# Up-projection matmuls of the MLP regrouped to work on two column blocks at a time

A Trainium2 kernel in Tile, reviewed for correctness before it was run.

## The reference

~~~python
import math
import jax, jax.numpy as jnp
from jax import lax
import numpy as np
D_MODEL = 1024
BATCH = 1
SEQ = 256
DEPTH = 1
HEAD_DIM = 64
N_HEADS = D_MODEL // HEAD_DIM
N_HEADS_A = N_HEADS // 2
N_HEADS_B = N_HEADS - N_HEADS_A
WIDTH_A = N_HEADS_A * HEAD_DIM
WIDTH_B = N_HEADS_B * HEAD_DIM
DILATED_PAIRS = ((128, 1), (512, 4), (2048, 16))
MOBA_BLOCK = 256
MOBA_TOPK = 3
MOBA_QUERY_CHUNK = 16
D_FF = 4 * D_MODEL
PLE_DIM = 256
EPS = 1e-6
kernel_name = 'hybrid_dilated_moba_block'
def alibi_slopes(n):
    return jnp.asarray(np.array([2.0 ** (-8.0 * (i + 1) / n) for i in range(n)], dtype=np.float32))
def rmsnorm(x, g):
    xf = x.astype(jnp.float32)
    y = xf * lax.rsqrt(jnp.mean(xf * xf, axis=-1, keepdims=True) + EPS)
    return (y * g.astype(jnp.float32)).astype(x.dtype)
def dilated_branch(q, k, v, slopes, window, dilation):
    b, h, s, hd = q.shape
    nk = window // dilation
    c = nk
    span = dilation * c
    s_pad = -(-s // span) * span
    L = s_pad // dilation
    nc = L // c
    def to_sub(t):
        t = jnp.pad(t, ((0, 0), (0, 0), (0, s_pad - s), (0, 0))).reshape(b, h, L, dilation, hd)
        return jnp.swapaxes(t, 2, 3).reshape(b, h, dilation, nc, c, hd)
    def with_prev(t):
        prev = jnp.pad(t[:, :, :, :-1], ((0, 0), (0, 0), (0, 0), (1, 0), (0, 0), (0, 0)))
        return jnp.concatenate([prev, t], axis=4)
    qs, ks, vs = to_sub(q), to_sub(k), to_sub(v)
    kk, vv = with_prev(ks), with_prev(vs)
    scores = jnp.einsum('bhrnqd,bhrnkd->bhrnqk', qs, kk,
                        preferred_element_type=jnp.float32) * (hd ** -0.5)
    qi = jnp.arange(c)[:, None]
    ki = jnp.arange(2 * c)[None, :]
    m = c + qi - ki
    key_sub = jnp.arange(nc)[:, None, None] * c + ki[None] - c
    valid = (m >= 0) & (m <= nk) & (key_sub >= 0)
    bias = -slopes[None, :, None, None, None, None] * (m * dilation).astype(jnp.float32)
    scores = jnp.where(valid, scores + bias, -jnp.inf)
    lse = jax.nn.logsumexp(scores, axis=-1)
    probs = jnp.exp(scores - lse[..., None])
    out = jnp.einsum('bhrnqk,bhrnkd->bhrnqd', probs, vv, preferred_element_type=jnp.float32)
    def from_sub(t):
        rest = t.shape[5:]
        t = jnp.swapaxes(t.reshape((b, h, dilation, L) + rest), 2, 3)
        return t.reshape((b, h, s_pad) + rest)[:, :, :s]
    return from_sub(out), from_sub(lse)
def dilated_mixture(q, k, v, slopes):
    outs, lses = [], []
    for window, dilation in DILATED_PAIRS:
        o, l = dilated_branch(q, k, v, slopes, window, dilation)
        outs.append(o)
        lses.append(l)
    w = jax.nn.softmax(jnp.stack(lses, 0), axis=0)
    return jnp.sum(w[..., None] * jnp.stack(outs, 0), axis=0)
def moba_attention(q, k, v, slopes):
    b, h, s, hd = q.shape
    bs = MOBA_BLOCK
    s_pad = -(-s // bs) * bs
    nblk = s_pad // bs
    pad = ((0, 0), (0, 0), (0, s_pad - s), (0, 0))
    q, k, v = jnp.pad(q, pad), jnp.pad(k, pad), jnp.pad(v, pad)
    kb = k.reshape(b, h, nblk, bs, hd)
    vb = v.reshape(b, h, nblk, bs, hd)
    kmean = jnp.mean(kb.astype(jnp.float32), axis=3)
    pos = jnp.arange(s_pad)
    own = pos // bs
    gate = jnp.einsum('bhsd,bhnd->bhsn', q.astype(jnp.float32), kmean)
    past = jnp.arange(nblk)[None, :] < own[:, None]
    gate = jnp.where(past, gate, -jnp.inf)
    ksel = min(MOBA_TOPK, nblk)
    _, top_idx = lax.top_k(gate, ksel)
    top_valid = top_idx < own[:, None]
    own_b = jnp.broadcast_to(own[None, None, :, None], (b, h, s_pad, 1)).astype(top_idx.dtype)
    sel = jnp.concatenate([top_idx, own_b], axis=-1)
    sel_valid = jnp.concatenate([top_valid, jnp.ones((b, h, s_pad, 1), dtype=bool)], axis=-1)
    nsel = ksel + 1
    qc = MOBA_QUERY_CHUNK
    nq = s_pad // qc
    scale = hd ** -0.5
    bi = jnp.arange(b)[:, None, None, None]
    hi = jnp.arange(h)[None, :, None, None]
    def chunkify(t):
        t = t.reshape((b, h, nq, qc) + t.shape[3:])
        return jnp.moveaxis(t, 2, 0)
    def step(args):
        q_c, sel_c, val_c, pos_c = args
        kg = kb[bi, hi, sel_c]
        vg = vb[bi, hi, sel_c]
        sc = jnp.einsum('bhqd,bhqjkd->bhqjk', q_c, kg,
                        preferred_element_type=jnp.float32) * scale
        key_pos = sel_c[..., None] * bs + jnp.arange(bs)
        dist = pos_c[None, None, :, None, None] - key_pos
        mask = val_c[..., None] & (dist >= 0)
        sc = jnp.where(mask, sc - slopes[None, :, None, None, None] * dist.astype(jnp.float32), -jnp.inf)
        pr = jax.nn.softmax(sc.reshape(b, h, qc, nsel * bs), axis=-1).reshape(b, h, qc, nsel, bs)
        return jnp.einsum('bhqjk,bhqjkd->bhqd', pr, vg, preferred_element_type=jnp.float32)
    out = lax.map(step, (chunkify(q), chunkify(sel), chunkify(sel_valid), pos.reshape(nq, qc)))
    out = jnp.moveaxis(out, 0, 2).reshape(b, h, s_pad, hd)
    return out[:, :, :s]
def split_heads(t, nh):
    b, s, _ = t.shape
    t = t.reshape(b, s, 3, nh, HEAD_DIM).transpose(2, 0, 3, 1, 4)
    return t[0], t[1], t[2]
def merge_heads(t):
    b, h, s, hd = t.shape
    return t.transpose(0, 2, 1, 3).reshape(b, s, h * hd)
def setup_inputs(seed: int = 0) -> dict:
    key = jax.random.key(seed)
    ks = jax.random.split(key, 16)
    f32 = jnp.float32
    def nrm(k, shape, fan_in):
        return jax.random.normal(k, shape, f32) * fan_in ** -0.5
    def gain(k, shape):
        return 1.0 + 0.02 * jax.random.normal(k, shape, f32)
    return {
        'x': jax.random.normal(ks[0], (BATCH, SEQ, D_MODEL), f32),
        'p': jax.random.normal(ks[1], (DEPTH, BATCH, SEQ, PLE_DIM), f32),
        'g_attn': gain(ks[2], (DEPTH, D_MODEL)),
        'w_in': nrm(ks[3], (DEPTH, D_MODEL, 3 * D_MODEL), D_MODEL),
        'g_out_a': gain(ks[4], (DEPTH, WIDTH_A)),
        'g_out_b': gain(ks[5], (DEPTH, WIDTH_B)),
        'w_out': nrm(ks[6], (DEPTH, D_MODEL, D_MODEL), D_MODEL),
        'g_mlp': gain(ks[7], (DEPTH, D_MODEL)),
        'w_up': nrm(ks[8], (DEPTH, D_MODEL, D_FF), D_MODEL),
        'w_down': nrm(ks[9], (DEPTH, D_FF, D_MODEL), D_FF),
        'g_ple': gain(ks[10], (DEPTH, D_MODEL)),
        'w_ple_gate': nrm(ks[11], (DEPTH, D_MODEL, D_MODEL), D_MODEL),
        'b_ple_gate': 0.02 * jax.random.normal(ks[12], (DEPTH, D_MODEL), f32),
        'w_ple_proj': nrm(ks[13], (DEPTH, PLE_DIM, D_MODEL), PLE_DIM),
        'g_final': gain(ks[14], (D_MODEL,)),
    }
def reference(x, p, g_attn, w_in, g_out_a, g_out_b, w_out, g_mlp, w_up, w_down,
              g_ple, w_ple_gate, b_ple_gate, w_ple_proj, g_final):
    slopes = alibi_slopes(N_HEADS)
    slopes_a = slopes[0::2]
    slopes_b = slopes[1::2]
    h = x
    for i in range(DEPTH):
        hn = rmsnorm(h, g_attn[i])
        qkv = hn @ w_in[i]
        qa, ka, va = split_heads(qkv[..., :3 * WIDTH_A], N_HEADS_A)
        qb, kb, vb = split_heads(qkv[..., 3 * WIDTH_A:], N_HEADS_B)
        ya = rmsnorm(merge_heads(dilated_mixture(qa, ka, va, slopes_a)), g_out_a[i])
        yb = rmsnorm(merge_heads(moba_attention(qb, kb, vb, slopes_b)), g_out_b[i])
        y = jnp.concatenate([ya, yb], axis=-1).astype(h.dtype) @ w_out[i]
        h = h + y
        hn = rmsnorm(h, g_mlp[i])
        h = h + jnp.square(jax.nn.relu(hn @ w_up[i])) @ w_down[i]
        gate = jax.nn.sigmoid(rmsnorm(h, g_ple[i]) @ w_ple_gate[i] + b_ple_gate[i])
        h = h + gate * (p[i] @ w_ple_proj[i])
    return rmsnorm(h, g_final)
_first_inputs = setup_inputs
def setup_inputs(seed=0):
    import zlib
    import numpy as np
    out = dict(_first_inputs(seed))
    spreads = {}
    factors = {'g_attn': 2.684,
     'g_out_a': 5.787,
     'g_out_b': 5.429,
     'g_mlp': 3.915,
     'g_ple': 8.0,
     'b_ple_gate': 8.0,
     'g_final': 2.894}
    for name, (base, spread) in spreads.items():
        noise = np.random.default_rng([zlib.crc32(name.encode()), seed]).standard_normal(out[name].shape)
        drawn = base * np.exp(spread * noise) if base else spread * noise
        out[name] = __import__('jax').numpy.asarray(drawn.astype(out[name].dtype))
    for name, factor in factors.items():
        out[name] = (out[name] * factor).astype(out[name].dtype)
    return out
_narrow_inputs = setup_inputs
def setup_inputs(seed=0):
    out = dict(_narrow_inputs(seed))
    wider = {'g_out_a': 3.97, 'g_out_b': 4.04, 'g_ple': 12.0, 'b_ple_gate': 12.0, 'g_final': 3.25}
    for name, times in wider.items():
        mean = out[name].mean()
        out[name] = (mean + times * (out[name] - mean)).astype(out[name].dtype)
    return out
_drawn_inputs = setup_inputs
def setup_inputs(seed=0):
    import zlib
    import numpy as np
    out = dict(_drawn_inputs(seed))
    spreads = {}
    factors = {}
    for name, (base, spread) in spreads.items():
        noise = np.random.default_rng([zlib.crc32(name.encode()), seed]).standard_normal(out[name].shape)
        drawn = base * np.exp(spread * noise) if base else spread * noise
        out[name] = __import__('jax').numpy.asarray(drawn.astype(out[name].dtype))
    for name, factor in factors.items():
        out[name] = (out[name] * factor).astype(out[name].dtype)
    return out
~~~

## The kernel before

This version passed the check below.

~~~python
import math
from contextlib import ExitStack
import numpy as np
import concourse.bass as bass
import concourse.tile as tile
from concourse import mybir
from concourse._compat import with_exitstack
F32 = mybir.dt.float32
F32R = mybir.dt.float32r
BF16 = mybir.dt.bfloat16
AF = mybir.ActivationFunctionType
ALU = mybir.AluOpType
PSUM = bass.MemoryType.PSUM
P = 128
S = 256
DM = 1024
KT = DM // P
HD = 64
NH = 16
NPAIR = 4
DFF = 4096
EPS = 1e-6
BIG = 1e30
SLOPES = [float(np.float32(2.0 ** (-8.0 * (i + 1) / NH))) for i in range(NH)]
WARM = 30
@with_exitstack
def block_kernel(ctx: ExitStack, tc: tile.TileContext, a: dict):
    nc = tc.nc
    outer = ctx.enter_context(tc.tile_pool(name="outer", bufs=1))
    wraw = ctx.enter_context(tc.tile_pool(name="wraw", bufs=4))
    wspl = ctx.enter_context(tc.tile_pool(name="wspl", bufs=4))
    psum = ctx.enter_context(tc.tile_pool(name="psum", bufs=8, space=PSUM))
    n_ps = [0]
    def bank():
        n_ps[0] += 1
        return psum.tile([P, 512], F32, tag="ps", name=f"ps{n_ps[0]}")
    head = outer.tile([P, 4 * KT + S], F32, name="head")
    gv = head[:, : 4 * KT].rearrange("p (g k) -> p g k", k=KT)
    class Slab:
        def __init__(self, src, nk, g=None, k0=0, n=2):
            self.src, self.nk, self.cols, self.g, self.k0 = src, nk, 2048 // nk, g, k0
            self.n = n if g is None else nk
        def load(self):
            self.raw = wraw.tile([P, self.nk, self.cols], F32, tag="raw", name="raw")
            nc.sync.dma_start(self.raw, self.src)
        def halves(self, i, part=slice(0, 1)):
            def both():
                if i == 0 and not part.start:
                    self.hi = wspl.tile([P, self.nk, self.cols], F32R, tag="hi", name="hi")
                    self.lo = wspl.tile([P, self.nk, self.cols], F32R, tag="lo", name="lo")
                w = 2048 // self.n
                sl = slice(int((i + part.start) * w), int((i + part.stop) * w))
                return [t.rearrange("p k c -> p (k c)")[:, sl] for t in (self.raw, self.hi, self.lo)]
            made = {}
            sc = gv[:, self.g, self.k0 + i : self.k0 + i + 1] if self.g is not None else None
            def hi():
                made["t"] = r, h, l = both()
                if sc is None:
                    nc.scalar.activation(h, r, AF.Copy)
                else:
                    nc.scalar.activation(h, r, AF.Copy, scale=sc)
            def lo():
                r, h, l = made["t"]
                if sc is None:
                    nc.vector.tensor_tensor(l, r, h.bitcast(F32), op=ALU.subtract)
                else:
                    nc.vector.scalar_tensor_tensor(
                        l, r, sc, h.bitcast(F32), op0=ALU.mult, op1=ALU.subtract)
            return hi, lo
        def pieces(self):
            def piece(h):
                return lambda: [f() for f in h]
            return [piece(self.halves(i)) for i in range(self.n)]
    class Unit:
        def __init__(self, slabs, steps, inserts=None, n=None, cost=None):
            self.slabs, self.steps, self.inserts, self.n, self.cost = slabs, steps, inserts or {}, n, cost
    clock = [0.0]
    events = []
    def at(t, f, cost=0.0):
        events.append((t, len(events), f, cost))
    def within(dt, f, cost=0.0):
        at(clock[0] + dt, f, cost)
    def run_events(until):
        while True:
            due = [e for e in events if e[2] is not None and e[0] <= min(until, clock[0])]
            if not due:
                return
            e = min(due, key=lambda e: e[:2])
            events[e[1]] = (e[0], e[1], None, 0.0)
            e[2]()
            clock[0] += e[3]
    later = []
    def defer(n, f):
        later.append([n, f])
    def tick():
        for e in list(later):
            e[0] -= 1
            if e[0] <= 0:
                later.remove(e)
                e[1]()
    def run_units(units):
        with tc.manual_schedule(engines=ORDERED):
            first_loads()
            first_splits()
            for i, u in enumerate(units[:7]):
                for s in units[i + 2].slabs:
                    s.load()
                for f in u.inserts.get(0, []):
                    f()
                if i:
                    t, d = clock[0], u.n * u.cost
                    pieces = [(s, p) for s in units[i + 1].slabs for p in range(s.n)]
                    for n, (s, p) in enumerate(pieces):
                        hi, lo = s.halves(p)
                        dt = d * (n / len(pieces) if i > 1 else 0.35 + 0.65 * n / len(pieces))
                        at(t + dt, hi)
                        at(t + dt + 1.1, lo)
                for j, step in enumerate(u.steps()):
                    if i:
                        clock[0] += u.cost
                        run_events(1e9)
                    for f in u.inserts.get(j + 1, []):
                        f()
            while any(e[2] for e in events):
                clock[0] = min(e[0] for e in events if e[2])
                run_events(1e9)
        for i, u in list(enumerate(units))[7:]:
            for s in units[i + 2].slabs if i + 2 < len(units) else []:
                s.load()
            todo = [p for s in (units[i + 1].slabs if i + 1 < len(units) else []) for p in s.pieces()]
            made = 0
            ins = dict(u.inserts)
            for f in ins.pop(0, []):
                f()
            for j, step in enumerate(u.steps()):
                want = min(len(todo), math.ceil(len(todo) * (j + 1) / (0.8 * u.n)))
                while made < want:
                    todo[made]()
                    made += 1
                with tc.issue_after(last_mm[0].ins):
                    for f in ins.pop(j + 1, []):
                        f()
                    tick()
            for j in sorted(ins):
                for f in ins[j]:
                    f()
            while made < len(todo):
                todo[made]()
                made += 1
    ORDERED = {mybir.EngineType.PE, mybir.EngineType.DVE, mybir.EngineType.Activation, mybir.EngineType.Pool}
    def first_splits():
        for k in range(KT):
            if k in (0, 1, 2, 4):
                x_split(k, k + (1 if k < 2 else 2))
            sv, sq = (slabs_in[u][k // 4] for u in range(2))
            for part in (slice(0, 0.5), slice(0.5, 1)) if k == 0 else [slice(0, 1)]:
                for f in sv.halves(k % 4, part):
                    f()
            for f in sq.halves(k % 4):
                f()
            if k == 4:
                x_split(6, 8)
            if k:
                x_squares({1: range(2), 2: range(2, 4), 4: range(4, 8)}.get(k, ()))
    def mm3(ps, lhs, rhs, start, stop):
        nc.tensor.matmul(ps, lhs[0], rhs[0], start=start, stop=False)
        nc.tensor.matmul(ps, lhs[0], rhs[1], start=False, stop=False)
        last_mm[0] = nc.tensor.matmul(ps, lhs[1], rhs[0], start=False, stop=stop)
    last_mm = [None]
    warm = outer.tile([P, P], BF16, name="warm")
    nc.vector.memset(warm, 0.0)
    wps = bank()
    for _ in range(WARM):
        nc.tensor.matmul(wps[:, :P], warm, warm, start=True, stop=True)
    def act_pair(name):
        both = outer.tile([P, KT, 2, S], F32R, tag="aT", name=name)
        return both[:, :, 0], both[:, :, 1], both.rearrange("p k h s -> p k (h s)")
    h_sb = outer.tile([P, 2, DM], F32, name="h_sb")
    stat = outer.tile([P, 64], F32, name="stat")
    mhalf = outer.tile([P, 2], F32, name="mhalf")
    nc.vector.memset(mhalf, -0.5)
    n_stat = [0]
    def st(n=1):
        c = n_stat[0]
        n_stat[0] += n
        return stat[:, c : c + n]
    def rstd_of(sums, n, width):
        ms, r = st(n), st(n)
        nc.vector.tensor_scalar(ms, sums, 1.0 / width, EPS, op0=ALU.mult, op1=ALU.add)
        nc.gpsimd.tensor_tensor(r, ms, mhalf[:, :n], op=ALU.pow)
        return r
    attn_pool = tc.tile_pool(name="attn", bufs=1)
    ap = attn_pool.__enter__()
    win = a["w_in"]
    slabs_in = [[Slab(win[u, :, 4 * i : 4 * i + 4], 4, n=4 if u < 2 else 2) for i in range(2)]
                for u in range(6)]
    xT = ap.tile([P, KT, S], F32, tag="xy", name="xT")
    aT = act_pair("x")
    x_rows = lambda k0, k1: xT[:, k0:k1] if k0 else head[:, 4 * KT :].unsqueeze(1)
    for s in slabs_in[0] + slabs_in[1]:
        s.raw = wraw.tile([P, 4, 512], F32, tag="raw", name="raw")
        s.load = lambda: None
    nc.scalar.copy(stat[:, 63:], mhalf[:, :1])
    nc.sync.dma_start(head, a["head"])
    halves = [slice(0, 256), slice(256, 512)]
    def block_load(u, k0, k1, col=slice(0, 512)):
        s, r = slabs_in[u][k0 // 4], slice(k0 % 4, (k1 - 1) % 4 + 1)
        nc.sync.dma_start(s.raw[:, r, col], s.src[:, r, col])
    def x_load(k0, k1):
        nc.sync.dma_start(xT[:, k0:k1], a["xT"][:, k0:k1])
    for col in halves:
        block_load(0, 0, 1, col)
    block_load(1, 0, 1)
    x_load(1, 2)
    for u in range(2):
        block_load(u, 1, 2)
    x_load(2, 4)
    for k in (2, 3):
        for u in range(2):
            block_load(u, k, k + 1)
    x_load(4, 8)
    for k in (4, 6):
        for u in range(2):
            block_load(u, k, k + 2)
    def x_split(k0, k1):
        for k in range(k0, k1):
            x, g, hi, lo = x_rows(k, k + 1)[:, 0], gv[:, 0, k : k + 1], aT[0][:, k], aT[1][:, k]
            nc.scalar.activation(hi, x, AF.Copy, scale=g)
            nc.vector.scalar_tensor_tensor(lo, x, g, hi.bitcast(F32), op0=ALU.mult, op1=ALU.subtract)
    consts = ap.tile([P, 3 * S], F32, name="consts")
    ident = outer.tile([P, P], F32, name="ident")
    dist_a, logc, dist_b = (consts[:, i * S : (i + 1) * S] for i in range(3))
    def first_loads():
        nc.sync.dma_start(ident, a["consts"][:, 3 * S :])
        slabs_in[2][0].load()
        nc.sync.dma_start(consts[:, : 2 * S], a["consts"][:, : 2 * S])
        slabs_in[2][1].load()
    def late_loads():
        nc.sync.dma_start(consts[:, 2 * S :], a["consts"][:, 2 * S : 3 * S])
        nc.sync.dma_start(h_sb, a["x"])
    ones = outer.tile([P, P], F32, name="ones")
    nc.vector.memset(ones, 1.0)
    rb = ap.tile([P, 2 * S], F32, name="rb")
    xr = {}
    xsq = ap.tile([P, S], F32, name="xsq")
    def x_squares(ks):
        for k in ks:
            x = x_rows(k, k + 1)[:, 0]
            if k == 0:
                nc.scalar.activation(xsq, x, AF.Square)
            else:
                sq = ap.tile([P, S], F32, tag="sq", name="sq", bufs=2)
                nc.scalar.activation(sq, x, AF.Square)
                nc.vector.tensor_tensor(xsq, xsq, sq, op=ALU.add)
    def sum_tokens(sums):
        ps = bank()
        for t in range(2):
            nc.tensor.matmul(ps[:, t : t + 1], sums[:, t * P : (t + 1) * P], ones[:, :1], start=True, stop=True)
        return ps[:, :2]
    def x_stats():
        xr["r"] = rstd_of(sum_tokens(xsq), 2, DM)
    def x_diag():
        diag = ap.tile([P, 2, P], F32, name="diag")
        for t in range(2):
            nc.vector.tensor_scalar(diag[:, t], ident, xr["r"][:, t : t + 1], None, op0=ALU.mult)
        xr["diag"] = diag
    def x_bcast():
        ps = bank()
        for t in range(2):
            nc.tensor.matmul(ps[:, t * P : (t + 1) * P], ones, xr["diag"][:, t], start=True, stop=True)
        nc.vector.tensor_copy(rb[:, :S], ps[:, :S])
        nc.scalar.mul(rb[:, S:], ps[:, :S], -(HD ** -0.5))
    pr = {}
    vt = {}
    yT = [[ap.tile([P, NPAIR, S], F32R, name=f"y0{n}") for n in ("hi", "lo")]]
    ysum = [ap.tile([P, S], F32, name=f"ysum{g}") for g in range(2)]
    def evac_qk(g, j, ps):
        d = pr[g, j] = {}
        def mult():
            d["raw"] = ap.tile([P, 2 * S], F32, tag="qk", name="qk", bufs=2)
            nc.vector.tensor_tensor(d["raw"], ps, rb, op=ALU.mult)
        def hi():
            d["hi"] = ap.tile([P, 2 * S], F32R, tag="qkhi", name="qkhi", bufs=3)
            nc.scalar.activation(d["hi"], d["raw"], AF.Copy)
        def lo():
            d["lo"] = ap.tile([P, 2 * S], F32R, tag="qklo", name="qklo", bufs=3)
            nc.vector.tensor_tensor(d["lo"], d["raw"], d["hi"].bitcast(F32), op=ALU.subtract)
            d["q"], d["k"] = ([t[:, i * S : (i + 1) * S] for t in (d["hi"], d["lo"])] for i in range(2))
        t = clock[0]
        n = NPAIR * g + j
        dt = 0.1 if n != 1 else 2.6
        at(t + dt, mult)
        at(t + dt + 0.7, hi)
        at(t + dt + 1.4, lo)
        at(max(t + dt + 3.2, 3.4 + 8.4 * n), lambda: block(n))
    def block(n):
        for f, m, cost in ((values, n - 2, 0.8), (turn, n - 1, 0.65), (scores, n, 0.75)):
            if 0 <= m < 2 * NPAIR and (f is not values or m < 2 * NPAIR - 1):
                f(m // NPAIR, m % NPAIR)
                clock[0] += cost
    biases = {}
    def make_bias(g, j):
        bias = biases[g, j] = ap.tile([P, 2, S], F32, tag="bias", name="bias", bufs=2)
        for h in range(2):
            head = 2 * j + h
            sl = SLOPES[2 * head + g]
            nc.gpsimd.tensor_scalar(bias[:, h], dist_b if g else dist_a, sl, 1.0, op0=ALU.mult, op1=ALU.mult)
            if g == 0:
                nc.gpsimd.tensor_tensor(bias[:, h], bias[:, h], logc, op=ALU.subtract)
    def scores(g, j):
        d = pr[g, j]
        ps = [bank(), bank()]
        for c, w, q0 in ((0, S, P), (S, P, 0)):
            for i, (a_, b_) in enumerate(((0, 0), (0, 1), (1, 0))):
                for h in range(2):
                    r = slice(h * HD, (h + 1) * HD)
                    last_mm[0] = nc.tensor.matmul(ps[h][:, c : c + w], d["q"][a_][r, q0 : q0 + P], d["k"][b_][r, :w],
                                                  start=i == 0, stop=i == 2)
        sc = ap.tile([P, 2, 3 * P], F32, tag="sc", name="sc", bufs=2)
        pb = d["p"] = ap.tile([P, 2, 3 * P], F32, tag="pb", name="pb", bufs=2)
        nm = ap.tile([P, 3, 4], F32, tag="nm", name="nm", bufs=3)
        parts = ((0, slice(P, 3 * P)), (1, slice(0, P)))
        def reduce(h):
            nc.vector.tensor_tensor_reduce(
                sc[:, h, P:], ps[h][:, :S], biases[g, j][:, h], 1.0, 3e38,
                op0=ALU.add, op1=ALU.min, accum_out=nm[:, 0, 2 * h : 2 * h + 1])
            nc.vector.tensor_tensor_reduce(
                sc[:, h, :P], ps[h][:, S : S + P], biases[g, j][:, h, P:], 1.0, 3e38,
                op0=ALU.add, op1=ALU.min, accum_out=nm[:, 0, 2 * h + 1 : 2 * h + 2])
        def exp(h):
            for i, sl in parts:
                c = slice(2 * h + i, 2 * h + i + 1)
                nc.scalar.activation(pb[:, h, sl], sc[:, h, sl], AF.Exp, bias=nm[:, 0, c], scale=-1.0,
                                     accum_out=nm[:, 1, c])
        def recip():
            nc.vector.reciprocal(nm[:, 2], nm[:, 1])
        def norm():
            for h in range(2):
                for i, sl in parts:
                    r = nm[:, 2, 2 * h + i : 2 * h + i + 1]
                    if i:
                        nc.gpsimd.tensor_scalar(pb[:, h, sl], pb[:, h, sl], r, 1.0, op0=ALU.mult, op1=ALU.mult)
                    else:
                        nc.scalar.activation(pb[:, h, sl], pb[:, h, sl], AF.Copy, scale=r)
        n = NPAIR * g + j
        within(0.75, lambda: reduce(0))
        within(1.4, lambda: reduce(1))
        within(1.9, lambda: exp(0))
        within(2.9, lambda: exp(1))
        within(4.7, recip)
        within(4.8, norm)
        if n < 7:
            within(0.8, lambda: make_bias((n + 1) // NPAIR, (n + 1) % NPAIR))
        if n == 7:
            within(8.0, lambda: block(8))
    def turn(g, j):
        d = pr[g, j]
        d["pT"] = []
        for h in range(2):
            ps = bank()
            for c in range(3):
                nc.tensor.transpose(ps[:, c * P : (c + 1) * P], d["p"][:, h, c * P : (c + 1) * P], ident)
            def copy(h=h, ps=ps):
                pT = ap.tile([P, 3 * P], F32, tag="pT", name="pT", bufs=4)
                (nc.scalar.copy if h else nc.vector.tensor_copy)(pT, ps[:, : 3 * P])
                d["pT"].append(pT)
            within(0.5 + 0.3 * h, copy)
        if (g, j) == (1, NPAIR - 1):
            within(2.6, lambda: values(g, j), 0.9)
    def values(g, j):
        d = pr[g, j]
        ps = bank()
        v = vt[g]
        for h in range(2):
            cols = slice((2 * j + h) * HD, (2 * j + h + 1) * HD)
            o = ps[h * HD : (h + 1) * HD]
            nc.tensor.matmul(o[:, :S], v[:, 0, cols], d["pT"][h][:, :S], start=True, stop=False)
            last_mm[0] = nc.tensor.matmul(o[:, P:S], v[:, 1, cols], d["pT"][h][:, S:], start=False, stop=True)
        if j == 0 and g == 1:
            y1 = ap.tile([P, 2, NPAIR, S], F32R, tag="xy", name="y1")
            yT.append([y1[:, 0], y1[:, 1]])
        yh, yl = yT[g]
        gain = gv[:, 1, NPAIR * g + j : NPAIR * g + j + 1]
        def hi():
            nc.scalar.activation(yh[:, j], ps[:, :S], AF.Copy, scale=gain)
            if j == 0:
                nc.scalar.activation(ysum[g], ps[:, :S], AF.Square)
            else:
                sq = ap.tile([P, S], F32, tag="sq", name="sq", bufs=2)
                nc.scalar.activation(sq, ps[:, :S], AF.Square)
                nc.gpsimd.tensor_tensor(ysum[g], ysum[g], sq, op=ALU.add)
        def lo():
            nc.vector.scalar_tensor_tensor(yl[:, j], ps[:, :S], gain, yh[:, j].bitcast(F32),
                                           op0=ALU.mult, op1=ALU.subtract)
        within(1.0, hi)
        within(1.6, lo)
        if j == NPAIR - 1 and g == 0:
            within(3.6, lambda: y_stats(g), 0.3)
    yr = {}
    def y_stats(g):
        yr[g] = rstd_of(sum_tokens(ysum[g]), 2, NPAIR * P)
    def qk_one(tiles, sl, j, c, k):
        if k == c == 0:
            tiles[j] = bank()
        s = sl[k // 4]
        col = slice((2 * j + c) * P, (2 * j + c + 1) * P)
        mm3(tiles[j][:, c * S : (c + 1) * S], (s.hi[:, k % 4, col], s.lo[:, k % 4, col]),
            (aT[0][:, k], aT[1][:, k]), k == c == 0, c == 1 and k == KT - 1)
    def qk_steps(u, g, j0):
        def steps():
            tiles = {}
            for j in range(2):
                for k in range(KT):
                    for c in range(2):
                        qk_one(tiles, slabs_in[u], j, c, k)
                        if k == KT - 1 and c:
                            within(0.36, lambda j=j: evac_qk(g, j0 + j, tiles[j]))
                        yield
        return steps
    held = {}
    def v_evac(g):
        for t in range(2):
            nc.scalar.activation(vt[g][:, t], held[g][t], AF.Copy, scale=xr["r"][:, t : t + 1])
    def v_step(u, g, k, t):
        if k == t == 0:
            vt[g] = ap.tile([P, 2, 512], F32, tag="vt", name="vt", bufs=2)
            held[g] = [bank() for _ in range(2)]
        s = slabs_in[u][k // 4]
        tok = slice(t * P, (t + 1) * P)
        mm3(held[g][t], (aT[0][:, k, tok], aT[1][:, k, tok]), (s.hi[:, k % 4], s.lo[:, k % 4]),
            k == 0, k == KT - 1)
    def v_steps(u, g):
        def steps():
            for k in range(KT):
                for t in range(2):
                    v_step(u, g, k, t)
                    yield
        return steps
    def first_steps():
        tiles = {}
        for k in range(KT):
            if k == 0:
                vt[0] = ap.tile([P, 2, 512], F32, tag="vt", name="vt", bufs=2)
                held[0] = [bank() for _ in range(2)]
                s = slabs_in[0][0]
                for col in halves:
                    for t in range(2):
                        tok = slice(t * P, (t + 1) * P)
                        mm3(held[0][t][:, col], (aT[0][:, 0, tok], aT[1][:, 0, tok]),
                            (s.hi[:, 0, col], s.lo[:, 0, col]), not col.start, False)
                yield
                yield
            else:
                for t in range(2):
                    v_step(0, 0, k, t)
                    yield
            for j in range(2):
                for c in range(2):
                    qk_one(tiles, slabs_in[1], j, c, k)
                    yield
        for j in range(2):
            evac_qk(0, j, tiles[j])
    def early(n):
        return list(slabs_in[2][n // 2].halves(n % 2))
    def b_evac():
        within(0.5, lambda: v_evac(1))
    def late_pieces():
        for n in (2, 3):
            hi, lo = early(n)
            at(1.3 * (n - 2), hi)
            at(1.3 * (n - 2) + 1.1, lo)
    units = [
        Unit(slabs_in[0] + slabs_in[1], first_steps,
             {33: [x_stats], 37: [x_diag] + early(0), 41: [x_bcast, lambda: make_bias(0, 0)], 43: early(1),
              48: [late_pieces, lambda: v_evac(0)]}),
        Unit(slabs_in[2], qk_steps(2, 0, 2), {14: [late_loads]}, 32, 0.36),
        Unit(slabs_in[5], v_steps(5, 1), {16: [b_evac]}, 16, 0.681),
        Unit(slabs_in[3], qk_steps(3, 1, 0), None, 32, 0.36),
        Unit(slabs_in[4], qk_steps(4, 1, 2), None, 32, 0.36),
    ]
    slabs_out = [Slab(a["w_out"][i], 2) for i in range(4)]
    hsum = st(4)
    slab_ple = Slab(a["w_ple"], 2)
    ple = outer.tile([P, 2, DM], F32, name="ple")
    p2 = []
    def p_load():
        p2.append(ap.tile([P, 2, S], F32, tag="qk", name="pT", bufs=2))
        nc.sync.dma_start(p2[0], a["pT"])
        def hi():
            p2.append(ap.tile([P, 2, S], F32R, tag="qkhi", name="p2hi", bufs=3))
            nc.scalar.activation(p2[1], p2[0], AF.Copy)
        def lo():
            p2.append(ap.tile([P, 2, S], F32R, tag="qklo", name="p2lo", bufs=3))
            nc.vector.tensor_tensor(p2[2], p2[0], p2[1].bitcast(F32), op=ALU.subtract)
        within(7.0, hi)
        within(8.0, lo)
    def o_steps(g):
        def steps():
            for i, (t, n) in enumerate(((0, 0), (1, 0), (0, 1), (1, 1))):
                ps = bank()
                for k in range(NPAIR):
                    s = slabs_out[2 * g + k // 2]
                    tok, col = slice(t * P, (t + 1) * P), slice(n * 512, (n + 1) * 512)
                    mm3(ps, (yT[g][0][:, k, tok], yT[g][1][:, k, tok]),
                        (s.hi[:, k % 2, col], s.lo[:, k % 2, col]), k == 0, k == NPAIR - 1)
                    yield
                nc.vector.scalar_tensor_tensor(
                    h_sb[:, t, col], ps, yr[g][:, t : t + 1], h_sb[:, t, col],
                    op0=ALU.mult, op1=ALU.add)
                if g:
                    defer(4 if i < 3 else 7, lambda t=t, n=n: (to_features(aT2, t, n), row_sum(hsum, t, n)))
        return steps
    def to_features(dst, t, n):
        ps = bank()
        for c in range(4):
            nc.tensor.transpose(ps[:, c * P : (c + 1) * P],
                                h_sb[:, t, (4 * n + c) * P : (4 * n + c + 1) * P], ident)
        v = ps.rearrange("p (c t) -> p c t", t=P)
        o = [d[:, 4 * n : 4 * n + 4, t * P : (t + 1) * P] for d in dst]
        nc.scalar.activation(o[0], v, AF.Copy)
        nc.vector.tensor_tensor(o[1], v, o[0].bitcast(F32), op=ALU.subtract)
    def row_sum(dst, t, n):
        junk = outer.tile([P, 512], F32, tag="junk2", name="junk2", bufs=1)
        nc.scalar.activation(junk, h_sb[:, t, n * 512 : (n + 1) * 512], AF.Square,
                             accum_out=dst[:, 2 * t + n : 2 * t + n + 1])
    def rstd_h(sums):
        s2 = st(2)
        v = sums.rearrange("p (t n) -> p t n", n=2)
        nc.vector.tensor_tensor(s2, v[:, :, 0], v[:, :, 1], op=ALU.add)
        return rstd_of(s2, 2, DM)
    state = {}
    def alloc_aT2():
        state["aT2"] = act_pair("h")
    class Lazy:
        def __init__(self, name): self.name = name
        def __getitem__(self, i): return state[self.name][i]
        def __iter__(self): return iter(state[self.name])
    aT2 = Lazy("aT2")
    units += [
        Unit(slabs_out[:2], o_steps(0), {2: [p_load]}, 16, 0.681),
        Unit([slab_ple], lambda: ple_steps(), None, 8, 0.681),
        Unit(slabs_out[2:], o_steps(1), {0: [alloc_aT2], 2: [lambda: y_stats(1)]}, 16),
    ]
    NU = DFF // 512
    slabs_up = [[Slab(a["w_up"][u, :, 4 * i : 4 * i + 4], 4, g=2, k0=4 * i) for i in range(2)] for u in range(NU)]
    slabs_dn = [[Slab(a["w_down"][2 * u + i], 2) for i in range(2)] for u in range(NU)]
    slabs_gt = [[Slab(a["w_gate"][n, :, 4 * i : 4 * i + 4], 4, g=3, k0=4 * i) for i in range(2)] for n in range(2)]
    mp = {}
    uT = {}
    def open_mlp():
        attn_pool.__exit__(None, None, None)
        mp["p"] = ctx.enter_context(tc.tile_pool(name="mlp", bufs=1))
        m = mp["p"]
        mp["bg"] = m.tile([P, 2, DM], F32, name="bg")
        nc.sync.dma_start(mp["bg"], bass.AP(tensor=a["bg"].tensor, offset=a["bg"].offset, ap=[[0, P], [DM, 2], [1, DM]]))
    def act(u, q, ps):
        m = mp["p"]
        b = m.tile([P, S], F32, tag="r", name="r", bufs=3)
        nc.scalar.copy(b, ps[:, S:])
        z = m.tile([P, S], F32, tag="z0", name="z0", bufs=3)
        nc.vector.tensor_tensor(z, ps[:, :S], b, op=ALU.add)
        sq = m.tile([P, S], F32, tag="sq", name="sq", bufs=3)
        nc.vector.scalar_tensor_tensor(sq, z, 0.0, z, op0=ALU.max, op1=ALU.mult)
        hi, lo = (t[:, q] for t in uT[u])
        nc.scalar.activation(hi, sq, AF.Copy)
        nc.vector.tensor_tensor(lo, sq, hi.bitcast(F32), op=ALU.subtract)
    def up_steps(u):
        def steps():
            if u == 0:
                open_mlp()
            uT[u] = [mp["p"].tile([P, 4, S], F32R, tag=f"u{n}", name="u", bufs=3) for n in ("hi", "lo")]
            def one(ps, c, k):
                s = slabs_up[u][k // 4]
                col = slice(c * P, (c + 1) * P)
                nc.tensor.matmul(ps, s.hi[:, k % 4, col], aT2[2][:, k], start=k == 0, stop=False)
                last_mm[0] = nc.tensor.matmul(ps[:, S:], s.lo[:, k % 4, col], aT2[0][:, k],
                                              start=False, stop=k == KT - 1)
            b = [None] * 4
            for ks in (range(4), range(4, 8)) if u == 0 else (range(8),):
                for c in range(4):
                    if ks[0] == 0:
                        b[c] = bank()
                    for k in ks:
                        one(b[c], c, k)
                        yield
                    if ks[-1] == KT - 1:
                        act(u, c, b[c])
        return steps
    dn = {}
    gsum = st(4)
    def r2_stats():
        r = rstd_h(hsum)
        r2 = st(2)
        nc.vector.tensor_tensor(r2, r, r, op=ALU.mult)
        dn["r2"] = r2
    def dn_steps(u):
        def steps():
            if u == 0:
                dn["ps"] = {(t, n): bank() for t in range(2) for n in range(2)}
            def one(t, n, c):
                s = slabs_dn[u][c // 2]
                tok, col = slice(t * P, (t + 1) * P), slice(n * 512, (n + 1) * 512)
                mm3(dn["ps"][t, n], (uT[u][0][:, c, tok], uT[u][1][:, c, tok]),
                    (s.hi[:, c % 2, col], s.lo[:, c % 2, col]), u == 0 and c == 0, u == NU - 1 and c == 3)
            if u < NU - 1:
                for c in range(4):
                    for t in range(2):
                        for n in range(2):
                            one(t, n, c)
                            yield
                return
            state["aT2"] = act_pair("g")
            for t in range(2):
                for n in range(2):
                    for c in range(4):
                        one(t, n, c)
                        yield
                    col = slice(n * 512, (n + 1) * 512)
                    nc.vector.scalar_tensor_tensor(h_sb[:, t, col], dn["ps"][t, n], dn["r2"][:, t : t + 1],
                                                   h_sb[:, t, col], op0=ALU.mult, op1=ALU.add)
                    defer(3, lambda t=t, n=n: (to_features(aT2, t, n), row_sum(gsum, t, n)))
        return steps
    def ple_steps():
        for t in range(2):
            for n in range(2):
                ps = bank()
                tok, col = slice(t * P, (t + 1) * P), slice(n * 512, (n + 1) * 512)
                for k in range(2):
                    mm3(ps, (p2[1][:, k, tok], p2[2][:, k, tok]),
                        (slab_ple.hi[:, k, col], slab_ple.lo[:, k, col]), k == 0, k == 1)
                    yield
                nc.scalar.copy(ple[:, t, col], ps)
    fin = {}
    osum = [st(8), st(8)]
    PIECES = [[(0, 512), (512, 512)], [(0, 256), (256, 256), (512, 256), (768, 256)]]
    ORDER = [[(0, 0), (1, 0)], [(0, 1), (1, 1), (1, 2), (1, 3)]]
    def gate_unit(n):
        def steps():
            for t, i in ORDER[n]:
                c, w = PIECES[t][i]
                ps = bank()[:, :w]
                tok, col = slice(t * P, (t + 1) * P), slice(c % 512, c % 512 + w)
                for k in range(KT):
                    s = slabs_gt[c // 512][k // 4]
                    mm3(ps, (aT2[0][:, k, tok], aT2[1][:, k, tok]), (s.hi[:, k % 4, col], s.lo[:, k % 4, col]),
                        k == 0, k == KT - 1)
                    yield
                if n == 0 and t == 0:
                    fin["r"] = rstd_h(gsum)
                gate_out(ps, t, i)
        return Unit(slabs_gt[n], steps, None, KT * len(ORDER[n]))
    def gate_out(ps, t, i):
        m = mp["p"]
        c, w = PIECES[t][i]
        col = slice(c, c + w)
        last = i == len(PIECES[t]) - 1
        bias, gain = mp["bg"][:, 0], mp["bg"][:, 1]
        z = m.tile([P, 512], F32, tag="z", name="z", bufs=2)[:, :w]
        nc.vector.scalar_tensor_tensor(z, ps, fin["r"][:, t : t + 1], bias[:, col], op0=ALU.mult, op1=ALU.add)
        sg = m.tile([P, 512], F32, tag="sg", name="sg", bufs=2)[:, :w]
        nc.scalar.activation(sg, z, AF.Sigmoid)
        so = osum[t]
        mean, r = so[:, 6:7], so[:, 7:8]
        if i == 0:
            fin["hg", t] = m.tile([P, DM], F32, tag="hg", name="hg", bufs=2)
        hg = fin["hg", t]
        h = h_sb[:, t, col]
        nc.vector.tensor_tensor(sg, sg, ple[:, t, col], op=ALU.mult)
        nc.vector.tensor_tensor(h, h, sg, op=ALU.add)
        if not last:
            nc.scalar.activation(z, h, AF.Square, accum_out=so[:, i : i + 1])
            nc.gpsimd.tensor_tensor(hg[:, col], h, gain[:, col], op=ALU.mult)
            nc.gpsimd.tensor_scalar(mean, so[:, i : i + 1], 1.0 / DM, mean if i else EPS, op0=ALU.mult, op1=ALU.add)
            return
        nc.vector.tensor_tensor_reduce(z, h, h, 1.0 / DM, mean, op0=ALU.mult, op1=ALU.add,
                                       accum_out=so[:, i : i + 1])
        nc.gpsimd.tensor_tensor(r, so[:, i : i + 1], mhalf[:, :1], op=ALU.pow)
        nc.vector.tensor_tensor(hg[:, col], h, gain[:, col], op=ALU.mult)
        nc.vector.tensor_scalar(hg[:, :640], hg[:, :640], r, None, op0=ALU.mult)
        nc.scalar.activation(hg[:, 640:], hg[:, 640:], AF.Copy, scale=r)
        nc.sync.dma_start(a["out"][t], hg)
    units.append(Unit(slabs_up[0], up_steps(0), {8: [r2_stats]}, 32))
    for u in range(1, NU):
        units.append(Unit(slabs_up[u], up_steps(u), None, 32))
        units.append(Unit(slabs_dn[u - 1], dn_steps(u - 1), None, 16))
    units.append(Unit(slabs_dn[NU - 1], dn_steps(NU - 1), None, 16))
    for n in range(2):
        units.append(gate_unit(n))
    run_units(units)
def _tables():
    d = 128 + np.arange(P)[:, None] - np.arange(S)[None, :]
    ok = d >= 0
    cnt = (ok & (d <= 128)).astype(int) + (ok & (d % 4 == 0)) + (ok & (d % 16 == 0))
    dist_a = np.where(cnt > 0, d, BIG)
    dist_b = np.where(ok, d, BIG)
    logc = np.log(np.maximum(cnt, 1))
    return np.concatenate([dist_a, logc, dist_b, np.eye(P)], axis=1).astype(np.float32)
def kernel(**inputs):
    import concourse.bacc as _bacc
    import concourse.tile as _tile
    from concourse.bass_utils import run_bass_kernel_spmd as _run
    i = {k: np.asarray(v) for k, v in inputs.items()}
    c = np.ascontiguousarray
    def rows(w, nk):
        return c(w.reshape(-1, nk, P, w.shape[1]).transpose(0, 2, 1, 3))
    x = i["x"][0]
    w_in = i["w_in"][0]
    order = []
    for g in range(2):
        base = 3 * 512 * g
        qk = lambda j: [np.arange(base + o + j * P, base + o + (j + 1) * P) for o in (0, 512)]
        v = [np.arange(base + 1024, base + 1536)]
        order += qk(0) + qk(1) + qk(2) + qk(3) + v if g else v + qk(0) + qk(1) + qk(2) + qk(3)
    w_in = w_in[:, np.concatenate(order)]
    def cols(w, n):
        return c(w.reshape(KT, P, -1, n).transpose(2, 1, 0, 3))
    vec = lambda v: v.reshape(KT, P).T
    xT = c(x.T.reshape(KT, P, S).transpose(1, 0, 2))
    g = np.stack([vec(i["g_attn"][0]), vec(np.concatenate([i["g_out_a"][0], i["g_out_b"][0]])),
                  vec(i["g_mlp"][0]), vec(i["g_ple"][0])], axis=1)
    arrays = {
        "xT": xT,
        "x": c(x.reshape(2, P, DM).transpose(1, 0, 2)),
        "pT": c(i["p"][0, 0].T.reshape(2, P, S).transpose(1, 0, 2)),
        "head": c(np.concatenate([g.reshape(P, -1), xT[:, 0]], axis=1)),
        "bg": c(np.stack([i["b_ple_gate"][0], i["g_final"]])),
        "consts": _tables(),
        "w_in": cols(w_in, 512),
        "w_out": rows(i["w_out"][0], 2),
        "w_up": cols(i["w_up"][0], 512),
        "w_down": rows(i["w_down"][0], 2),
        "w_ple": rows(i["w_ple_proj"][0], 2)[0],
        "w_gate": cols(i["w_ple_gate"][0], 512),
    }
    nc = _bacc.Bacc("TRN2", target_bir_lowering=False, num_devices=1)
    aps = {k: nc.dram_tensor(f"in_{k}", v.shape, F32, kind="ExternalInput").ap() for k, v in arrays.items()}
    aps["out"] = nc.dram_tensor("out_0", (2, P, DM), F32, kind="ExternalOutput").ap()
    with _tile.TileContext(nc) as tc:
        block_kernel(tc, aps)
    r = _run(nc, [{f"in_{k}": v for k, v in arrays.items()}], core_ids=[0])
    return r.results[0]["out_0"].reshape(1, S, DM)
~~~

## The change

The MLP up-projection computes four 128-column blocks per unit, each into its own PSUM bank, with a hi-weight matmul of 512 columns and a lo-weight matmul of 256 columns per k tile. The change walks the blocks in pairs: for each k it issues the two hi matmuls and then the two lo matmuls, so that consecutive matmuls on the tensor engine alternate between banks. Each pair yields twice, so the unit still counts 32 steps for the work slotted in between. The activations of both blocks are traced once the pair's last k tile is done.

~~~diff
--- before.py
+++ after.py
@@ -568,24 +568,28 @@
         def steps():
             if u == 0:
                 open_mlp()
             uT[u] = [mp["p"].tile([P, 4, S], F32R, tag=f"u{n}", name="u", bufs=3) for n in ("hi", "lo")]
-            def one(ps, c, k):
+            def pair(c, k):
                 s = slabs_up[u][k // 4]
-                col = slice(c * P, (c + 1) * P)
-                nc.tensor.matmul(ps, s.hi[:, k % 4, col], aT2[2][:, k], start=k == 0, stop=False)
-                last_mm[0] = nc.tensor.matmul(ps[:, S:], s.lo[:, k % 4, col], aT2[0][:, k],
-                                              start=False, stop=k == KT - 1)
+                two = [(b[i], slice(i * P, (i + 1) * P)) for i in (c, c + 1)]
+                for ps, col in two:
+                    nc.tensor.matmul(ps, s.hi[:, k % 4, col], aT2[2][:, k], start=k == 0, stop=False)
+                for ps, col in two:
+                    last_mm[0] = nc.tensor.matmul(ps[:, S:], s.lo[:, k % 4, col], aT2[0][:, k],
+                                                  start=False, stop=k == KT - 1)
             b = [None] * 4
             for ks in (range(4), range(4, 8)) if u == 0 else (range(8),):
-                for c in range(4):
+                for c in (0, 2):
                     if ks[0] == 0:
-                        b[c] = bank()
+                        b[c : c + 2] = [bank(), bank()]
                     for k in ks:
-                        one(b[c], c, k)
+                        pair(c, k)
+                        yield
                         yield
                     if ks[-1] == KT - 1:
-                        act(u, c, b[c])
+                        for i in (c, c + 1):
+                            act(u, i, b[i])
         return steps
     dn = {}
     gsum = st(4)
     def r2_stats():
~~~

## The check

The check is the build for the chip, then a run in the instruction-level simulator with its race detector on. The run must end, and the outputs must be finite and agree with the reference within bounds. The ways it can end:

A. it passes
B. a data race: two accesses to the same memory (SBUF, PSUM or DRAM) that nothing orders, a PSUM bank conflict among them
C. a semaphore race: a wait that different increments can meet, or an increment or clear that is not ordered with a wait and can change what the wait sees
D. deadlock or hang: instructions wait on each other for ever, whether the build finds the cycle, the simulator stops, or the run times out
E. NaN or inf turns up in an output or on the way
F. wrong values: finite, but they differ from the reference by more than the check allows
G. a read of memory that was never written or still holds another tile's data, or an access out of bounds
H. the build refuses the kernel: no space, an operand or instruction that the hardware rules do not allow, or a check of the builder such as low-precision accumulation
I. the chip stops the program with an error

## The review, before the run

**Accumulation order.** Bank `b[c]` sees hi k, lo k, hi k+1, lo k+1 and so on, exactly as before. Only matmuls and transposes into other banks come in between.

`start=k == 0` sits on the 512-wide hi matmul, so it covers the whole bank before the lo matmul adds into `ps[:, S:]`. The Trainium skill's PSUM page says a first matmul clears the written bits of its own 2 KiB bank only. Two groups open in two banks therefore cannot disturb each other. `dn["ps"]` already keeps four groups open, and the old u = 0 path did too. The sums should be the same bit for bit.

**Step count.** For u = 0 there are 2 k ranges × 2 pairs × 4 k × 2 yields = 32. For the other units it is 2 × 8 × 2 = 32. `Unit(..., 32)` still holds. The pacing of `todo` and the insert at 8 land on the same step numbers.

**`aT2` in unit u = 0 (the place deserving the least trust).** The last `to_features(aT2, 1, 1)` is deferred by 7 when `o_steps(1)` finishes, so it is traced in the tick of step 7 of this unit. It writes k rows 4..7.
- The first k range is `range(4)`. It takes 2 pairs × 4 k × 2 yields = 16 steps, so the first read of k = 4 is traced after step 16.
- Rows 0..3 come from the (0,0) and (1,0) pieces, deferred by 4 after the 4th and 8th steps of `o_steps(1)`, so they are finished in that unit.
- Every read is traced after its write, and the framework's dependencies follow.

`r2_stats` at insert 8 follows the final `row_sum` at step 7.

**PSUM slots.** There are eight slots under tag `ps`. From `dn_steps(0)` on, four are held, leaving four for the up blocks.
- A pair takes two at first write, the second pair two more. The next unit's first pair takes slots freed by the previous `act` calls, which depend on nothing later.
- In u = 0 four `b` banks are open with one transposing bank and no `dn` banks, so at most five plus draining `o_steps` banks. Those drain through `h_sb` updates that need no new bank.
- `[bank(), bank()]` is followed at once by `pair`, which writes `b[c]` then `b[c+1]`. The order of first writes matches the order of creation.

**`act` on two blocks in a row.** The tags `r`, `z0` and `sq` have three buffers each, and each chain frees its own tiles. The ACT copy of `ps[:, S:]` precedes the DVE read of `ps[:, :S]` through `b`, so the two engines do not meet in one bank. The other block's reads are in another bank.

**`uT`.** All four `act(u, q)` calls are traced before unit `up(u)` ends, and `dn(u)` follows `up(u+1)` (or `dn(6)` for the last). Three buffers cover the two or three live versions.

**Weight slabs.** Pieces for unit i+1 are made during unit i, complete by 0.8 of its steps. Readers of both slabs still finish inside their unit, so the four `hi` and `lo` slots rotate as before.

**`issue_after(last_mm[0].ins)`.** `last_mm[0]` is still set on every pair, to the lo matmul of `b[c+1]`. The transposes placed after it are not needed by any matmul at or before that point, since rows 4..7 are read only later. No cycle forms.

**Scope.** `up_steps` is used only from unit index 8. `manual_schedule` covers `units[:7]`, so no fixed engine order is affected.

**Python details.** `pair` closes over `b`, which is assigned before the first call. `b[c : c + 2] = [...]` keeps length 4. In the second k range of u = 0 the banks are not reallocated because of `if ks[0] == 0`. Operand shapes and dtypes are unchanged, and no new SBUF is taken.

What remains is a latent ordering fault brought out by a different schedule.

A 95%, B 1%, C 0.5%, D 1.5%, E 0.3%, F 0.7%, G 0.5%, H 0.4%, I 0.1%.

Forecast: A.

## The result

The version passed the check. It also gave the right result on a Trainium2 chip.

## Why

The version passed the check and gave the right result on a trn2 chip. The change alters the order in which matmuls on different banks are issued, the point at which banks are taken and the point at which the activations are traced. The reasons below come from reading the code. No run with a part left out is shown, so every slip named here is not run.

**Accumulation in each bank.** For one block the order is still hi k, lo k, hi k+1, lo k+1. The added matmuls between them go to the other entry of `b[c : c + 2] = [bank(), bank()]`, which is another PSUM bank.

The first write to each bank is the full-width hi matmul with `start=k == 0`. The narrower lo matmul into `ps[:, S:]` comes after it with `start=False`. The Trainium skill's page on PSUM says that a starting matmul clears written bits only in its own 2 KiB bank, so the second block's start cannot disturb the first block's sum.

Writing `[bank()] * 2` would have put both blocks into one bank, and the second start would have overwritten the first block. Setting the start flag on only one of the two would have left the other adding to old contents wherever its bits were set.

**The split unit, u = 0.** The banks are taken under `if ks[0] == 0`, so the second k range keeps adding to the same four tiles. Without that guard the first four k tiles would have been lost.

**Reads of `aT2` in u = 0.** The last piece of `to_features` is deferred by 7 at the end of `o_steps(1)`. It is therefore traced at the seventh step of the next unit and writes k rows 4 to 7.
- The first k range takes 2 pairs × 4 k × 2 yields = 16 steps, so the first read of row 4 is traced after step 16.
- Rows 0 to 3 were traced at the eighth and twelfth steps of `o_steps(1)`.
- If the split had been dropped and each pair had yielded once, `pair(0, 4)` would have been traced at step 5, before the write at step 7.

**Pacing.** The two yields per pair keep the unit at 32 steps, 2 × 2 × 4 × 2 for u = 0 and 2 × 8 × 2 otherwise, matching `Unit(..., 32)`. The insert at 8, `r2_stats`, still follows the last `row_sum` of step 7. With a single yield per pair and the split kept, row 4 would first be read at step 9, still after step 7. The weight splits left over would go to the final `while made < len(todo)` loop. That slip would move work and leave the values alone.

**PSUM slots.** There are eight slots. `dn["ps"]` holds four from `dn_steps(0)` on, which leaves four. A pair takes two, and the second pair takes two more while the first pair is read out. Each is freed by its `act` chain, which needs only SBUF tiles and no further bank. In u = 0, before `dn["ps"]` exists, four `b` banks and one transpose bank come to five, beside banks that are still draining. No wait leads back to a later instruction.

**Reads of a finished bank.** In `act`, ScalarE copies `ps[:, S:]` into `b`, and VectorE's read of `ps[:, :S]` takes `b` as its other input. That dependency keeps the two engines apart in one bank. The two `act` calls use two of the three buffers of `r`, `z0` and `sq`.

**Not settled.** The check compares within bounds, so it does not show that the output is bit for bit the same as before. No timing is shown, so whether the regrouping helps is open.

## On a chip

The skill's PSUM page says that a mistake in accumulation flags gives wrong numbers on the chip with no error, that written bits there persist from earlier kernels, and that a comparison against a reference is what catches such a mistake. Here that comparison was also made on a chip and came out right. How many chip runs were made, or with what earlier state of the core, nothing shown tells.

## The review in hindsight

The forecast of A was right. Two steps decided it. The first was that each bank "sees hi k, lo k, hi k+1, lo k+1 and so on, exactly as before", which, with the separate banks and the full-width start, settles the sums and the written bits. The second was the step count of 16 before row 4 of `aT2` is read, set against the deferred write at step 7.

The bank count with `dn["ps"]` held was also worked out in numbers.

There are two small gaps. The review traced only the last piece that writes rows 4 to 7. The (0,1) piece writes the same rows for the other token half and is traced at the sixteenth step of `o_steps(1)`, also in time. For u = 0 it counted draining `o_steps` banks but not the transpose bank of that (0,1) piece, which also drains without needing a new bank. Neither changes the conclusion.

## What to carry to other kernels

When matmuls of several accumulation groups are interleaved, check that each group has its own PSUM bank and its first matmul carries the start flag, or that groups sharing a bank and quadrant use disjoint columns and only the first matmul issued there carries the start flag, and that the order within each bank is unchanged. When a loop body also paces other work through its yields, recount the steps and compare the first read of each operand with the step at which its deferred write is traced. Then recount the banks open at once against the slots, including those that another group holds for a long time.
